# A change to a kernel

A Trainium2 kernel in Tile. Each change is traced through the code before it is run; then its result is given, and at the end why.

## The inputs

From the reference program:

~~~python
D_MODEL = 1024
BATCH = 1
SEQ = 512
DEPTH = 1
CHUNK = 64
POOL_WIDTH = D_MODEL // 2
POOL_GROUPS = 4
POOL_GROUP_DIM = POOL_WIDTH // POOL_GROUPS
POOL_WINDOWS = (2, 4, 8, 16)
CONV_WIDTH = D_MODEL // 2
CONV_K = 31
D_FF = 4 * D_MODEL
IN_COLS = POOL_WIDTH + 2 * CONV_WIDTH + 2 * D_MODEL
EPS = 1e-6
DEPTH_2 = 2
N_A_LAYERS = DEPTH_2 // 2
N_B_LAYERS = DEPTH_2 - N_A_LAYERS
A_HEADS = 8
A_DK = 128
A_DV = 128
A_CONV = 4
A_CHUNK = 64
A_QK = A_HEADS * A_DK
A_V = A_HEADS * A_DV
A_IN = 2 * A_QK + 2 * A_V + 2 * A_HEADS
B_HEADS = 16
B_KV_HEADS = 4
B_GROUP = B_HEADS // B_KV_HEADS
B_DH = 64
B_WINDOW = 128
B_BLOCK = 128
FFN_DIM = 2816
FFN_CONV = 3
_drawn_inputs = setup_inputs
def setup_inputs(seed=0):
    out = dict(first_inputs(seed))
    for name, value in second_inputs(seed + 1).items():
        if name != "x":
            out[name + "_2"] = value
    return out
def setup_inputs(seed=0):
    import zlib
    import numpy as np
    out = dict(_drawn_inputs(seed))
    spreads = {}
    factors = {'conv_ln_b': 5.376,
     'a_onorm_2': 3.128,
     'kv_norm_2': 4.917,
     'kv_b_2': 5.575,
     'b_norm_2': 8.0,
     'b_b_q_2': 8.0,
     'b_b_o_2': 14.699,
     'f_conv_b_2': 4.492,
     'b_sinks_2': 8.0}
    for name, (base, spread) in spreads.items():
        noise = np.random.default_rng([zlib.crc32(name.encode()), seed]).standard_normal(out[name].shape)
        drawn = base * np.exp(spread * noise) if base else spread * noise
        out[name] = __import__('jax').numpy.asarray(drawn.astype(out[name].dtype))
    for name, factor in factors.items():
        out[name] = (out[name] * factor).astype(out[name].dtype)
    return out
~~~

## The kernel

This version passes the check below. Parts that the changes do not touch are left out, as marked.

~~~python
from contextlib import ExitStack
from itertools import chain, islice
import numpy as np
import concourse.bass as bass
import concourse.tile as tile
from concourse import mybir
from concourse._compat import with_exitstack
F32 = mybir.dt.float32
F32R = mybir.dt.float32r
I32 = mybir.dt.int32
AF = mybir.ActivationFunctionType
ALU = mybir.AluOpType
PSUM = bass.MemoryType.PSUM
P = 128
S = 512
D = 1024
NT = D // P
NB = S // P
Q = 32
ROWS = Q + 8
EPS = 1e-6
CONV_K = 31
WINDOWS = (2, 4, 8, 16)
FH = 2816
NH = FH // P
HEADS = 8
NEG = -1.0e30
def _stream(w, order=None):
    k, m = w.shape[0] // P, w.shape[1] // P
    t = w.reshape(k, P, m, P).transpose(2, 0, 1, 3)
    if order is not None:
        t = t[np.asarray(order)]
    t = t.reshape(k * m // 8, 8, P, P).transpose(0, 2, 1, 3)
    return np.ascontiguousarray(t.reshape(k * m // 8, P, 8 * P))
def _col(v):
    return v.reshape(-1, P).T
def _taps(w):
    k, c = w.shape
    return w.reshape(k, c // P, P).transpose(2, 1, 0).reshape(P, -1)
EARLY = 12
W_IN_ORDER = [c for j in range(4) for c in (4 + j, 8 + j)] + [
    c for j in range(8) for c in (12 + j, 20 + j)]
W_IN_ORDER[8 + EARLY:8 + EARLY] = range(4)
A_IN_ORDER = [c for h in range(8) for c in (8 + h, h, 16 + h)] + list(range(24, 32))
F_UP_ORDER = [c for j in range(NH) for c in (j, NH + j)]
HALVES = slice(0, S // 2), slice(S // 2, S)
SPLIT = 24
AHEAD = 7
VECS = {}
NA, NBB, NO = 13, 9, (12, 3)
XLEAD = 1
SD = 6, 11, 14
GROUP = 4
STAGES = ("mixer1", "mlp1", "delta", "ffn0", "attn", "ffn1", "final")
def _pack(i):
    f = {k: np.asarray(v) for k, v in i.items()}
    vecs = {
        "pool_scale": _col(f["pool_scale"][0]),
        "conv_w": _taps(f["conv_w"][0]),
# ... lines 60 to 70 left out
        "b_norm": _col(f["b_norm_2"][0]),
        "bq": _col(_qperm(f["b_b_q_2"][0])),
        "bo": _col(f["b_b_o_2"][0]),
        "f_norm0": _col(f["f_norm_2"][0]),
        "f_norm1": _col(f["f_norm_2"][1]),
# ... lines 76 to 94 left out
    wd = f["w_down"][0]
    a["w_down0"] = _stream(wd[:2048])
    a["w_down1"] = _stream(wd[2048:])
    cnt = np.zeros((P, 64), np.float32)
    for g, w in enumerate(WINDOWS):
        cnt[:, g * 16:g * 16 + w] = 1.0 / np.arange(1, w + 1, dtype=np.float32)
    a["cnt"] = cnt
    a["ident"] = np.eye(P, dtype=np.float32)
    w = f["a_w_in_2"][0]
    a["a_w_in"] = _stream(w[:, :4096], A_IN_ORDER)
    ba = np.zeros((D, P), np.float32)
    ba[:, :16] = w[:, 4096:]
    a["a_w_ba"] = _stream(ba)
    a["a_rows"] = np.ascontiguousarray(np.broadcast_to(
        np.concatenate([f["a_A_log_2"][0], f["a_dt_bias_2"][0]])[None], (P, 16)))
    wo = f["a_w_out_2"][0]
    a["a_w_out0"] = _stream(wo[:D // 2])
    a["a_w_out1"] = _stream(wo[D // 2:])
    for n in range(2):
        a[f"f_up{n}"] = _stream(f["f_w_up_2"][n], F_UP_ORDER)
        a[f"f_down{n}"] = _stream(f["f_w_down_2"][n])
    a["kw"] = _stream(f["kv_w_2"][:, :256])
    a["vw"] = np.ascontiguousarray(f["kv_w_2"][:, 256:].reshape(2, 4, P, 256).transpose(0, 2, 1, 3).reshape(2, P, 1024))
    a["vb"] = np.ascontiguousarray(np.broadcast_to(f["kv_b_2"][None, 256:], (P, 256)))
    a["wq"] = _stream(_qperm(f["b_w_q_2"][0]))
    a["wo"] = _stream(np.ascontiguousarray(_qperm(f["b_w_o_2"][0].T).T))
    so = _qperm(np.repeat(f["b_sinks_2"][0], 64))[::64]
    a["sinks"] = np.ascontiguousarray(np.broadcast_to(so[None], (P, 16)))
    dist = np.arange(P)[:, None] + P - np.arange(2 * P)[None, :]
    a["dist"] = np.where((dist >= 0) & (dist < P), -dist, NEG).astype(np.float32)
    i = np.arange(P)
    a["tri"] = (i[:, None] <= i[None, :]).astype(np.float32)
    a["negtri"] = np.where(i[:, None] <= i[None, :], 0.0, NEG).astype(np.float32)
    return a
def _qperm(w):
    idx = []
    for base in (0, 8):
        for j in range(4):
            for h in (base + j, base + 4 + j):
                idx.extend(range(h * 64, h * 64 + 64))
    return w[..., np.asarray(idx)]
class OutProj:
    LEAD = 3
    def __init__(self, net, src, xs, done):
        self.net, self.xs, self.done, self.k = net, xs, done, 0
        self.kt = len(xs)
        self.st = net.stream(src, self.kt)
        self.ps = None
    def grow(self, aux=0):
        self.ps = [self.net.acc() for _ in range(self.LEAD)] + [self.net.aux() for _ in range(aux)]
    def head(self, upto):
        if self.ps is None:
            self.grow()
        while self.k < upto:
            for m, ps in enumerate(self.ps):
                self.net.mm3(ps, self.st(m, self.k), self.xs[self.k], self.k == 0, self.k == self.kt - 1)
                yield
            self.k += 1
    def rest(self):
        for _ in self.head(self.kt):
            pass
        for m, ps in enumerate(self.ps):
            self.done(m, ps)
        for m in range(len(self.ps), NT):
            self.done(m, self.net.lin(self.st, m, self.xs))
class Net:
    def __init__(self, ctx, tc, a, out, stages):
        self.tc, self.nc, self.a, self.out, self.stages = tc, tc.nc, a, out, stages
        e = ctx.enter_context
        self.cp = e(tc.tile_pool(name="cp", bufs=1))
        self.wp = e(tc.tile_pool(name="wp", bufs=3))
        self.xp = e(tc.tile_pool(name="xp", bufs=NT))
        self.hp = e(tc.tile_pool(name="hp", bufs=52))
        self.ctx = ctx
        self.tp = e(tc.tile_pool(name="tp", bufs=6))
        self.sp = e(tc.tile_pool(name="sp", bufs=12))
        self.dp = e(tc.tile_pool(name="dp", bufs=4, space=bass.MemoryType.DRAM))
# ... lines 172 to 175 left out
        self.slot = 0
    def name(self, s):
        self.n += 1
        return f"{s}{self.n}"
    def const(self, src, dt=F32):
        t = self.cp.tile(list(src.shape), dt, name=self.name("c"))
        self.nc.sync.dma_start(out=t, in_=src)
        return t
    def hconst(self, src):
        t = self.hid()[:, :src.shape[1]]
        self.nc.sync.dma_start(out=t, in_=src)
        return t
    def hid(self, dt=F32):
        return self.hp.tile([P, S], dt, tag="hid", name=self.name("h"))
    def tmp(self, dt=F32):
        return self.tp.tile([P, S], dt, tag="tmp", name=self.name("t"))
    def small(self, w=NB):
        return self.sp.tile([P, w], F32, tag="sm", name=self.name("s"))
    def acc(self):
        return self.ps.tile([P, S], F32, tag="mm", name=self.name("m"))
    def aux(self):
        return self.pa.tile([P, S], F32, tag="aux", name=self.name("a"))
    def vec(self, name, j=0):
        if name is None:
            return self.first[:, j:j + 1]
        o, _ = VECS[name]
        return self.vecs[:, o + j:o + j + 1]
    def weights(self, src, cols=8 * P):
        nc = self.nc
        raw = self.wp.tile([P, 8 * P], F32, tag="wr", name=self.name("wr"), bufs=3)[:, :cols]
        wh = self.wp.tile([P, 8 * P], F32R, tag="wh", name=self.name("wh"))[:, :cols]
        wl = self.wp.tile([P, 8 * P], F32R, tag="wl", name=self.name("wl"))[:, :cols]
        p = self.tc.cur_priority
        self.marks.append(p)
        with self.tc.high_priority(offset=p - self.marks[max(0, len(self.marks) - self.lead)]):
            nc.sync.dma_start(out=raw, in_=src)
            nc.scalar.copy(out=wh, in_=raw)
            nc.vector.tensor_tensor(out=wl, in0=raw, in1=wh.bitcast(F32), op=ALU.subtract)
        return wh, wl
    def later(self, step):
        p = self.tc.cur_priority
        self.slot = max(self.slot, p) + step
        return self.tc.high_priority(offset=p - self.slot)
    def stream(self, src, kt, units=()):
        units = dict(enumerate(units))
        def block(m, k):
            b = m * kt + k
            u, o = divmod(b, 8)
            if u not in units:
                units[u] = self.weights(src[u])
            wh, wl = units[u]
            return wh[:, o * P:(o + 1) * P], wl[:, o * P:(o + 1) * P]
        return block
    def mm3(self, ps, w, x, start, stop):
        nc = self.nc
        nc.tensor.matmul(ps, lhsT=w[0], rhs=x[0], start=start, stop=False)
        nc.tensor.matmul(ps, lhsT=w[0], rhs=x[1], start=False, stop=False)
        nc.tensor.matmul(ps, lhsT=w[1], rhs=x[0], start=False, stop=stop)
    def lin_steps(self, st, m, xs, done):
        ps = self.acc()
        n = len(xs)
        for k in range(n):
            self.mm3(ps, st(m, k), xs[k], k == 0, k == n - 1)
            if k == n - 1:
                done(ps)
            yield
    def lin(self, st, m, xs):
        got = []
        for _ in self.lin_steps(st, m, xs, got.append):
            pass
        return got[0]
    @staticmethod
    def weave(*jobs):
        jobs = [[g, n, 0] for g, n in jobs]
        while jobs:
            j = min(jobs, key=lambda t: (t[2] + 0.5) / t[1])
            j[2] += 1
            if next(j[0], jobs) is jobs:
                jobs.remove(j)
    def split(self, src, hi, lo, scale=None):
        nc = self.nc
        if scale is None:
            nc.scalar.copy(out=hi, in_=src)
            nc.vector.tensor_tensor(out=lo, in0=src, in1=hi.bitcast(F32), op=ALU.subtract)
        else:
            nc.scalar.activation(out=hi, in_=src, func=AF.Copy, scale=scale)
            nc.vector.scalar_tensor_tensor(out=lo, in0=src, scalar=scale, in1=hi.bitcast(F32),
                                           op0=ALU.mult, op1=ALU.subtract)
        return hi, lo
    def xsplit(self, k, src, scale):
        hi = self.xp.tile([P, S], F32R, tag="xh", name=self.name("xh"))
        lo = self.xp.tile([P, S], F32R, tag="xl", name=self.name("xl"))
        return self.split(src, hi, lo, scale)
    def hsplit(self, src, scale=None):
        return self.split(src, self.hid(F32R), self.hid(F32R), scale)
    def rsqrt(self, v, e=None):
# ... lines 272 to 275 left out
        for _ in range(3):
# ... lines 277 to 286 left out
    def colsum(self, x):
        ps = self.aux()
        for b in range(NB):
            self.nc.tensor.matmul(ps[:, b:b + 1], lhsT=x[:, b * P:(b + 1) * P], rhs=self.ones[:, 0:1],
                                  start=True, stop=True)
        return ps[:, :NB]
    def bcast(self, y, copy=True):
# ... lines 294 to 298 left out
        ps = self.aux()
        nc.tensor.matmul(ps, lhsT=self.ones, rhs=dg, start=True, stop=True)
        if not copy:
            return ps
        R = self.tp.tile([P, S], F32, tag="R", name=self.name("R"), bufs=2)
        nc.scalar.copy(out=R, in_=ps)
        return R
    def sumsq(self, acc, src):
        nc = self.nc
        if acc is None:
            acc = self.tp.tile([P, S], F32, tag="sq", name=self.name("sq"), bufs=2)
            nc.scalar.activation(out=acc, in_=src, func=AF.Square)
            return acc
        t = self.tmp()
        nc.scalar.activation(out=t, in_=src, func=AF.Square)
        nc.vector.tensor_tensor(out=acc, in0=acc, in1=t, op=ALU.add)
        return acc
    def rms(self, acc, n, copy=True):
        v = self.small()
        self.nc.vector.tensor_scalar(out=v, in0=self.colsum(acc), scalar1=1.0 / n, scalar2=EPS,
                                     op0=ALU.mult, op1=ALU.add)
        y = self.rsqrt(v)
        return y, self.bcast(y, copy)
    def setup(self):
        nc, a = self.nc, self.a
        self.vecs = self.cp.tile(list(a["vecs"].shape), F32, name="vecs")
        self.x = [self.hid() for _ in range(NT)]
        self.first = self.cp.tile([P, NT], F32, name="first")
        nc.sync.dma_start(out=self.first, in_=a["first"])
        self.ahead = self.weights(a["w_in"][0])
        for k in range(NT):
            nc.sync.dma_start(out=self.x[k], in_=a["xT"][k])
            if k == XLEAD:
                self.marks = [self.tc.cur_priority] * self.lead
        nc.sync.dma_start(out=self.vecs, in_=a["vecs"])
        self.ident = self.const(a["ident"])
        self.cnt = self.const(a["cnt"])
        self.ones = self.cp.tile([P, P], F32, name="ones")
        nc.gpsimd.memset(self.ones, 1.0)
        self.mean = self.cp.tile([P, P], F32, name="mean")
        nc.gpsimd.memset(self.mean, 1.0 / S)
    def prenorm(self, gain):
        sq, xs = None, []
        for k in range(NT):
            xs.append(self.xsplit(k, self.x[k], self.vec(gain, k)))
        for k in range(NT):
            sq = self.sumsq(sq, self.x[k])
        return xs, self.rms(sq, D)
    def lin_split(self, st, kt, xs, done):
        blocks = [(m, k) for m in range(NT) for k in range(kt)]
        mixed = blocks[-SPLIT][0] if blocks[-SPLIT][1] else None
        ps = {}
        def step(m, k, c):
            key = m, c.start if m == mixed else 0
            if key not in ps:
                ps[key] = self.acc()
            x = xs[k]
            self.mm3(ps[key][:, c], st(m, k), (x[0][:, c], x[1][:, c]), k == 0, k == kt - 1)
            if k == kt - 1:
                done(m, ps[key], c)
        for m, k in blocks[:-SPLIT]:
            for c in HALVES if m == mixed else (slice(0, S),):
                step(m, k, c)
        for c in HALVES:
# ... lines 363 to 365 left out
    def fold(self, sq, src, c, first):
        nc = self.nc
        if first:
            nc.scalar.activation(out=sq[:, c], in_=src, func=AF.Square)
            return
        t = self.tmp()
        nc.scalar.activation(out=t[:, c], in_=src, func=AF.Square)
        nc.vector.tensor_tensor(out=sq[:, c], in0=sq[:, c], in1=t[:, c], op=ALU.add)
    def half_rms(self, sq, i):
        nc = self.nc
        ps, h = self.aux(), S // 2
# ... lines 377 to 388 left out
    def begin(self, gain, heads=()):
# ... lines 390 to 395 left out
        R = []
# ... lines 397 to 400 left out
        xs = [(self.xp.tile([P, S], F32R, tag="xh", name=self.name("xh")),
               self.xp.tile([P, S], F32R, tag="xl", name=self.name("xl"))) for _ in range(NT)] if gain else []
# ... lines 403 to 418 left out
    def mixer1(self):
        nc, a = self.nc, self.a
        xs, (_, R) = self.prenorm(None)
        st = self.stream(a["w_in"], NT, [self.ahead])
# ... lines 423 to 440 left out
        def gate(j):
            pg = self.lin(st, 8 + j + (4 if j >= EARLY else 0), xs)
            t = self.hid()
            nc.vector.tensor_tensor(out=t, in0=pg, in1=R, op=ALU.mult)
            nc.scalar.activation(out=t, in_=t, func=AF.Sigmoid)
            gates.append(t)
        for j in range(EARLY):
            gate(j)
        pooled = []
        for g, w in enumerate(WINDOWS):
            pu = self.lin(st, 8 + EARLY + g, xs)
            u, m = self.hid(), self.tmp()
            nc.vector.tensor_tensor(out=u, in0=pu, in1=R, op=ALU.mult)
            cur, sh = u, 1
            while sh < w:
                nxt = self.tmp()
                nc.gpsimd.tensor_copy(out=nxt[:, :sh], in_=cur[:, :sh])
                nc.vector.tensor_tensor(out=nxt[:, sh:], in0=cur[:, sh:], in1=cur[:, :S - sh], op=ALU.add)
                cur, sh = nxt, sh * 2
            nc.vector.scalar_tensor_tensor(out=m, in0=cur, scalar=1.0 / w, in1=u, op0=ALU.mult, op1=ALU.subtract)
            nc.vector.tensor_tensor(out=m[:, :w], in0=cur[:, :w], in1=self.cnt[:, g * 16:g * 16 + w], op=ALU.mult)
            nc.vector.tensor_tensor(out=m[:, :w], in0=m[:, :w], in1=u[:, :w], op=ALU.subtract)
            pooled.append(self.hsplit(m))
        for j in range(EARLY, 16):
            gate(j)
        wh, wl = self.weights(a["pool_w"], 4 * P)
        mixed = []
        for g in range(4):
            ps = self.acc()
            self.mm3(ps, (wh[:, g * P:(g + 1) * P], wl[:, g * P:(g + 1) * P]), pooled[g], True, True)
            mixed.append(self.hsplit(ps, self.vec("pool_scale", g)))
        M = self.aux()
        for j, c in enumerate(conv):
            nc.tensor.matmul(M, lhsT=self.mean, rhs=c, start=j == 0, stop=j == 3)
        sq = None
        for c in conv:
            nc.vector.tensor_tensor(out=c, in0=c, in1=M, op=ALU.subtract)
            sq = self.sumsq(sq, c)
        _, R2 = self.rms(sq, S)
        act = []
        for j, c in enumerate(conv):
            nc.vector.tensor_tensor(out=c, in0=c, in1=R2, op=ALU.mult)
            nc.scalar.activation(out=c, in_=c, func=AF.Silu, scale=self.vec("ln_g", j), bias=self.vec("ln_b", j))
            act.append(self.hsplit(c))
        st = self.stream(a["w_pool_out"], 4)
        for j in range(NT):
            ps = self.lin(st, j, mixed)
            nc.vector.tensor_tensor(out=gates[2 * j], in0=ps, in1=gates[2 * j], op=ALU.mult)
        st = self.stream(a["w_conv_out"], 4)
        merged = []
        for j in range(NT):
# ... lines 492 to 494 left out
            nc.vector.tensor_tensor(out=t, in0=t, in1=gates[2 * j], op=ALU.add)
            merged.append(self.hsplit(t))
        st = self.stream(a["w_o"], NT)
        sq = self.tp.tile([P, S], F32, tag="sq", name=self.name("sq"), bufs=2)
        ys = [self.hid() for _ in range(NT)]
        def done(m, ps, c):
            self.fold(sq, ps[:, c], c, m == 0)
            nc.scalar.activation(out=ys[m][:, c], in_=ps[:, c], func=AF.Copy, scale=self.vec("g_mix_post", m))
        self.carry = self.lin_split(st, NT, merged, done), sq, ys
    def mlp1(self):
        nc, a = self.nc, self.a
        st = self.stream(a["w_up"], NT)
        xs, (_, R), pss = self.begin("g_mlp_pre", [(st, m) for m in range(3)])
# ... lines 508 to 522 left out
        sq = self.tp.tile([P, S], F32, tag="sq", name=self.name("sq"), bufs=2)
        def done(m, ps, c):
            t = part[m][:, c]
            nc.vector.tensor_tensor(out=t, in0=ps[:, c], in1=t, op=ALU.add)
            self.fold(sq, t, c, m == 0)
            nc.scalar.activation(out=t, in_=t, func=AF.Copy, scale=self.vec("g_mlp_post", m))
# ... lines 529 to 531 left out
    def sized(self, w, tag, bufs, dt=F32):
        return self.sp.tile([P, w], dt, tag=tag, name=self.name(tag), bufs=bufs)
    def conv4(self, ps, R, c, u=None):
# ... lines 535 to 546 left out
    def blk(self, t, b):
        return t[:, b * P:(b + 1) * P]
    def transpose4(self, src):
        ps = self.aux()
        for b in range(NB):
            self.nc.tensor.transpose(self.blk(ps, b), self.blk(src, b), self.ident)
        return ps
    def c4(self, t):
        return t[:, :P].rearrange("p (b c) -> p b c", c=Q)
    def quads(self):
        for q in range(0, P, Q):
            yield slice(q, q + Q)
    def mm4(self, lhs, rhs, k=slice(0, P), m=slice(0, P), n=slice(0, P)):
        ps = self.aux()
        o = slice(0, m.stop - m.start)
        for b in range(NB):
            self.nc.tensor.matmul(self.blk(ps, b)[o, n], lhsT=self.blk(lhs, b)[k, m], rhs=self.blk(rhs, b)[k, n],
                                  start=True, stop=True)
        return ps
    def rep(self, t, p=slice(0, P)):
        return t[p].unsqueeze(1).to_broadcast([p.stop - p.start, NB, t.shape[1]])
    def v4(self, t):
        return t[:, :S].rearrange("p (b c) -> p b c", c=P)
    def spill(self, t):
        d = self.dp.tile([P, S], F32, tag="spill", name=self.name("spill"), bufs=8)
        self.nc.sync.dma_start(out=d, in_=t)
        return d
    def unspill(self, d):
        t = self.hid()
        self.nc.sync.dma_start(out=t, in_=d)
        return t
    def delta_scalars(self, ps, y):
        nc, a = self.nc, self.a
        V, A = nc.vector, nc.scalar
        col = lambda n: self.cp.tile([P, NB, n], F32, name=self.name("d"))
# ... lines 582 to 588 left out
        V.tensor_scalar(out=t, in0=ba[:, :, 0:8], scalar1=-1.0, scalar2=80.0, op0=ALU.mult, op1=ALU.min)
        A.activation(out=t, in_=t, func=AF.Exp)
        V.tensor_scalar(out=t, in0=t, scalar1=1.0, scalar2=None, op0=ALU.add)
        V.reciprocal(out=beta, in_=t)
        rows = self.const(a["a_rows"])
        na = self.cp.tile([P, 8], F32, name="na")
        A.activation(out=na, in_=rows[:, 0:8], func=AF.Exp)
        yield
        z, e, u, c, sp = col(8), col(8), col(8), col(8), col(8)
        V.tensor_tensor(out=z, in0=ba[:, :, 8:16], in1=self.rep(rows[:, 8:16]), op=ALU.add)
        A.activation(out=e, in_=z, func=AF.Abs)
        A.activation(out=e, in_=e, func=AF.Exp, scale=-1.0)
        V.tensor_scalar(out=u, in0=e, scalar1=1.0, scalar2=None, op0=ALU.add)
        V.scalar_tensor_tensor(out=c, in0=u, scalar=-1.0, in1=e, op0=ALU.add, op1=ALU.subtract)
        V.reciprocal(out=sp, in_=u)
        V.tensor_tensor(out=c, in0=c, in1=sp, op=ALU.mult)
        A.activation(out=u, in_=u, func=AF.Ln)
        V.scalar_tensor_tensor(out=sp, in0=z, scalar=0.0, in1=u, op0=ALU.max, op1=ALU.add)
        V.tensor_tensor(out=sp, in0=sp, in1=c, op=ALU.subtract)
        g = col(8)
        V.scalar_tensor_tensor(out=g, in0=sp, scalar=-1.0, in1=self.rep(na), op0=ALU.mult, op1=ALU.mult)
        yield
        ps = self.aux()
# ... lines 612 to 619 left out
        A.activation(out=egl, in_=gl, func=AF.Exp)
        A.activation(out=egc, in_=gc, func=AF.Exp)
        V.tensor_tensor(out=ekl, in0=gl, in1=gc, op=ALU.subtract)
        A.activation(out=ekl, in_=ekl, func=AF.Exp)
        V.tensor_scalar(out=neg, in0=egc, scalar1=-1.0, scalar2=None, op0=ALU.mult)
# ... lines 625 to 630 left out
        A.copy(out=rows[0:ROWS], in_=pr[0:ROWS])
        lo = slice(Q, ROWS)
        V.tensor_tensor(out=rows[lo], in0=pr[lo], in1=rows[lo].bitcast(F32), op=ALU.subtract)
        ngc = col(8)
        V.tensor_scalar(out=ngc, in0=gc, scalar1=-1.0, scalar2=None, op0=ALU.mult)
        self.d = dict(ngc=ngc, beta=beta, egc=egc, ekl=ekl, egl=egl, neg=neg, rows=rows)
    def decay(self, h):
        pg = self.aux()
        self.nc.tensor.matmul(pg, lhsT=self.blk(self.sel[h // 4], h % 4), rhs=self.d["rows"], start=True, stop=False)
        self.nc.tensor.matmul(pg, lhsT=self.identr, rhs=self.negtri, start=False, stop=True)
        E = self.hid()
        for b in range(NB):
            self.nc.scalar.activation(out=self.blk(E, b), in_=self.blk(pg, b), func=AF.Exp,
                                      bias=self.d["ngc"][:, b, h:h + 1])
        return E
    def delta_fill(self, st, xs, R, start):
        for u in range(start, 3 * HEADS):
            yield from self.lin_steps(st, u, xs, lambda ps, u=u: self.projected(u, ps, R))
        yield from self.delta_gate(st, range(HEADS), xs, R)
    def projected(self, u, ps, R, scaled=None):
        h, i = divmod(u, 3)
        self.heads[h]["kqv"[i]] = self.conv4(ps, R, (8, 0, 16)[i] + h, scaled)
    def delta_a(self, h):
        nc, d, s = self.nc, self.d, self.heads[h]
        V, A = nc.vector, nc.scalar
# ... lines 656 to 660 left out
        A.copy(out=kT, in_=pk)
# ... lines 662 to 666 left out
        V.tensor_scalar(out=v, in0=ss, scalar1=EPS, scalar2=None, op0=ALU.add)
# ... lines 668 to 670 left out
        A.copy(out=vT, in_=self.transpose4(s["v"]))
# ... lines 672 to 683 left out
        E = self.decay(h)
        self.heads[h] = dict(E=E, k=s["k"], kd=kT, vb=vT, q=s["q"], x=x, z=z, rk=rk, rq=r[:, 4:8])
        yield
    def delta_b(self, h):
        nc, s = self.nc, self.heads[h]
        V = nc.vector
        LT, E = self.hid(), s["E"]
# ... lines 691 to 708 left out
    def delta_solve(self, g):
        nc = self.nc
        V = nc.vector
        src, dst = self.scr[g]
        n, m, h = GROUP * 4 * NB, Q // 2, S // Q
        L, W = [self.hid(), self.hid()], self.hid()
# ... lines 715 to 744 left out
        TT = self.hid()
# ... lines 746 to 749 left out
    def delta_merge(self, g):
        nc = self.nc
        V, A, T = nc.vector, nc.scalar, nc.tensor
# ... lines 753 to 757 left out
        at = lambda i: (hs[i // NB], i % NB)
        TTc, Tc, M = self.inv[g], self.hid(), self.hid()
        V.transpose(out=Tc, in_=TTc)
# ... lines 761 to 778 left out
        A.copy(out=M[q[1]], in_=p[q[0]])
        V.tensor_copy(out=M[q[3]], in_=p[q[2]])
# ... lines 781 to 804 left out
        def left(h, i, p):
            s, b = at(h * NB + i)
            T.matmul(p[top, i], lhsT=self.v4(s["LT"])[top, b, bot], rhs=T64[h // 2][top, i], start=True, stop=True)
        def right(h, i, p):
            s, b = at(h * NB + i)
            T.matmul(p[bot, i], lhsT=Ms[h][bot, i], rhs=s["t4"][bot, b, bot], start=True, stop=True)
        for h in range(0, GROUP + 2, 2):
# ... lines 812 to 817 left out
            if h < GROUP:
                M = self.hid()
# ... lines 820 to 825 left out
    def delta_c(self, h):
        nc, d, s = self.nc, self.d, self.heads[h]
        V, A = nc.vector, nc.scalar
        O = s["q"]
        state = None
        for n in range(NB):
            B = lambda t: self.blk(s[t], n)
# ... lines 833 to 860 left out
    def delta_d(self, h):
        nc, s = self.nc, self.heads[h]
        V, A = nc.vector, nc.scalar
        O = s["q"]
# ... lines 865 to 867 left out
        V.tensor_scalar(out=c, in0=s["rq"], scalar1=P ** -0.5, scalar2=None, op0=ALU.mult)
        V.tensor_tensor(out=t, in0=c, in1=c, op=ALU.mult)
        V.tensor_tensor(out=t, in0=t, in1=so, op=ALU.mult)
        V.tensor_scalar(out=t, in0=t, scalar1=1.0 / P, scalar2=EPS, op0=ALU.mult, op1=ALU.add)
        r = self.rsqrt(t)
        V.tensor_tensor(out=r, in0=r, in1=c, op=ALU.mult)
# ... lines 874 to 877 left out
        A.copy(out=oT, in_=self.transpose4(O))
        yield
        self.heads[h] = oT
    def delta_gate(self, st, hs, xs, R):
        nc = self.nc
        for h in hs:
            def done(ps, h=h):
                g, t = self.tmp(), self.hid()
                nc.vector.tensor_tensor(out=g, in0=ps, in1=R, op=ALU.mult)
                nc.scalar.activation(out=t, in_=g, func=AF.Silu)
                self.gates[h] = t
            yield from self.lin_steps(st, 24 + h, xs, done)
    def delta_begin(self):
        nc, a = self.nc, self.a
        A = nc.scalar
        st = self.stream(a["a_w_in"], NT)
        xs, (y, R), pss = self.begin("a_norm", [(self.stream(a["a_w_ba"], NT), 0), (st, 0), (st, 1)])
        bar = self.hid()
        A.copy(out=bar[0:16, :], in_=pss[0][0:16, :])
        ps = self.aux()
        us = [self.hid() for _ in range(AHEAD)]
        def scaled(u, p):
            nc.vector.tensor_tensor(out=us[u], in0=p, in1=R, op=ALU.mult)
# ... lines 901 to 903 left out
        self.identr = self.cp.tile([P, P], F32R, name="identr")
        A.copy(out=self.identr, in_=self.ident)
# ... lines 906 to 914 left out
        def scalars():
            for b in range(NB):
                nc.tensor.transpose(ps[:, b * 16:(b + 1) * 16], bar[0:16, b * P:(b + 1) * P], self.ident[0:16, 0:16])
            yield from self.delta_scalars(ps, y)
        def more():
            for u in range(2, AHEAD):
                yield from self.lin_steps(st, u, xs, lambda p, u=u: scaled(u, p))
        self.weave((more(), NT * (AHEAD - 2)), (scalars(), 5))
        self.inv = [None] * (HEADS // GROUP)
        self.scr = [[self.dp.tile([GROUP, NB, 4, Q, Q], F32, tag="scr", name=self.name("scr")) for _ in range(2)]
# ... lines 925 to 929 left out
    def delta(self):
        nc, a = self.nc, self.a
        V, A = nc.vector, nc.scalar
        if self.begun is None:
            self.delta_begin()
        st, xs, R = self.begun
        self.gates = [None] * HEADS
        os = [None] * HEADS
        def gated(hs):
            for h in hs:
                t = self.gates[h]
                V.tensor_tensor(out=t, in0=t, in1=self.heads[h], op=ALU.mult)
                os[h] = self.hsplit(t, self.vec("a_onorm"))
                yield
        def done(j, ps):
            V.tensor_tensor(out=self.x[j], in0=ps, in1=self.x[j], op=ALU.add)
        def unit(u):
            if u < 3 * HEADS:
                return self.lin_steps(st, u, xs, lambda ps: self.projected(u, ps, R))
            return self.delta_gate(st, [u - 3 * HEADS], xs, R)
        def first():
            so = self.stream(self.a["a_w_out0"], NT // 2)
            for m in range(NT):
                yield from self.lin_steps(so, m, os[:4], lambda ps, m=m: done(m, ps))
# ... lines 954 to 956 left out
        K = lambda n: (chain(*(unit(next(kqv)) for _ in range(n))), n * NT)
        G = lambda n: (chain(*(unit(next(gate)) for _ in range(n))), n * NT)
        H = lambda n: (islice(half, n), n)
# ... lines 960 to 963 left out
        C = lambda h: (c(h), 11)
        D = lambda *hs: (chain(*(self.delta_d(h) for h in hs)), 2 * len(hs))
        A = lambda *jobs: (chain(*jobs), sum(5 if j.__name__ == "delta_a" else 2 for j in jobs))
# ... lines 967 to 987 left out
        for _ in gated(range(4, 6)):
            pass
        out.xs = os[4:]
        out.grow(3)
        w((out.head(2), 12), D(6, 7))
        for _ in gated(range(6, 8)):
            pass
        out.xs = os[4:]
        out.rest()
    def ffn(self, i):
        nc, a = self.nc, self.a
        V, A = nc.vector, nc.scalar
        xs, (_, R) = self.prenorm(f"f_norm{i}")
        st = self.stream(a[f"f_up{i}"], NT)
        hs = []
        def conv3(ps, c, tag):
            u, y = self.tmp(), self.tmp()
            w = [self.vec(f"f_conv{i}", 3 * c + t) for t in range(3)]
            V.tensor_tensor(out=u, in0=ps, in1=R, op=ALU.mult)
            A.activation(out=y, in_=u, func=AF.Identity, scale=w[2], bias=self.vec(f"f_b{i}", c))
            for d in range(1, 3):
                V.scalar_tensor_tensor(out=y[:, d:], in0=u[:, :S - d], scalar=w[2 - d], in1=y[:, d:],
                                       op0=ALU.mult, op1=ALU.add)
            return y
        for j in range(NH):
            g = conv3(self.lin(st, 2 * j, xs), j, "g")
            A.activation(out=g, in_=g, func=AF.Silu)
            u = conv3(self.lin(st, 2 * j + 1, xs), NH + j, "u")
            V.tensor_tensor(out=u, in0=u, in1=g, op=ALU.mult)
            hs.append(self.hsplit(u))
        st = self.stream(a[f"f_down{i}"], NH)
        if i:
            sq = self.tp.tile([P, S], F32, tag="sq", name=self.name("sq"), bufs=2)
            def done(m, ps, c):
                x = self.x[m][:, c]
                V.tensor_tensor(out=x, in0=ps[:, c], in1=x, op=ALU.add)
                self.fold(sq, x, c, m == 0)
            self.carry = self.lin_split(st, NH, hs, done), sq
            return
        for j in range(NT):
            ps = self.lin(st, j, hs)
            V.tensor_tensor(out=self.x[j], in0=ps, in1=self.x[j], op=ALU.add)
    def attn(self):
        nc, a = self.nc, self.a
        V, A, T = nc.vector, nc.scalar, nc.tensor
        kx = [self.hsplit(self.x[k], self.vec("kv_norm", k)) for k in range(NT)]
        xs, (y, R) = self.prenorm("b_norm")
        st = self.stream(a["kw"], NT)
# ... lines 1036 to 1047 left out
        for b in range(NB):
            ps = self.acc()[:, :256]
            for k in range(NT):
# ... lines 1051 to 1053 left out
                T.matmul(ps, lhsT=x0, rhs=w[1], start=False, stop=False)
                T.matmul(ps, lhsT=x1, rhs=w[0], start=False, stop=k == NT - 1)
            t = self.hid()[:, :256]
            V.scalar_tensor_tensor(out=t, in0=ps, scalar=y[:, b:b + 1], in1=vb, op0=ALU.mult, op1=ALU.add)
            v.append(t)
        def bias(i):
            t = self.hid()
            for hh in range(2):
                h = 8 * (i // 4) + (i % 4) + 4 * hh
                A.activation(out=t[:, hh * 256:(hh + 1) * 256], in_=dist, func=AF.Copy,
                             scale=float(np.float32(2.0 ** (-8.0 * (h + 1) / 16))))
            return t
        def keys(t):
            got = []
            for hh in range(2):
                own = slice(64 * hh, 64 * hh + 64)
                hi, lo = self.hid(F32R), self.hid(F32R)
                for r in (slice(0, 64), slice(64, P)):
                    A.copy(out=hi[r], in_=t[own])
                for r in (slice(0, 64), slice(64, P)):
                    V.tensor_tensor(out=lo[r], in0=t[own], in1=hi[own].bitcast(F32), op=ALU.subtract)
                got.append((hi, lo))
            return got
        st = self.stream(a["wq"], NT)
        self.pairs = [None] * NT
        os = [None] * NT
        def done(j, ps):
            V.scalar_tensor_tensor(out=self.x[j], in0=ps, scalar=self.vec("bo", j), in1=self.x[j],
                                   op0=ALU.add, op1=ALU.add)
        out = OutProj(self, a["wo"], os, done)
        for i in range(NT + 2):
            jobs = []
            if i < NT:
                jobs.append((self.attn_q(st, i, xs, R), 8))
            if 0 <= i - 1 < NT:
                if i % 4 == 1:
                    kk = keys(kT[i // 4])
                jobs.append((self.attn_a(i - 1, kk, bias(i - 1), sinks), NA))
            if 0 <= i - 2 < NT:
                jobs.append((self.attn_b(i - 2, v, os), NBB))
            if i >= NT:
                jobs.append((out.head(6 if i == NT else 7), NO[0] if i == NT else NO[1]))
            self.weave(*jobs)
        out.rest()
    def attn_q(self, st, j, xs, R):
        V, A = self.nc.vector, self.nc.scalar
        def done(ps):
            q, b = self.tmp(), self.vec("bq", j)
            V.tensor_tensor(out=q, in0=ps, in1=R, op=ALU.mult)
            top, bot = slice(0, 64), slice(64, P)
            self.pairs[j] = self.hid(F32R), self.hid(F32R)
            for t, own, other in zip(self.pairs[j], (top, bot), (bot, top)):
                A.activation(out=t[own], in_=q[own], func=AF.Identity, bias=b[own])
                V.scalar_tensor_tensor(out=t[other], in0=q[own], scalar=b[own], in1=t[own].bitcast(F32),
                                       op0=ALU.add, op1=ALU.subtract)
        return self.lin_steps(st, j, xs, done)
    def attn_a(self, j, kt, bias, sinks):
        nc, q = self.nc, self.pairs[j]
        V, A, T = nc.vector, nc.scalar, nc.tensor
        m, den, es = self.small(8), self.small(8), self.small(8)
        s = [self.hid() for _ in range(NB)]
        for b2 in range(0, NB, 2):
            p = [self.aux(), self.aux()]
            for b in (b2, b2 + 1):
                lo = 0 if b else P
                for hh in range(2):
                    for t in range(2):
                        T.matmul(p[hh][:, (b - b2) * 256 + lo:(b - b2) * 256 + 256], lhsT=self.blk(q[hh], b),
                                 rhs=kt[hh][t][:, (b - 1) * P + lo:(b + 1) * P], start=t == 0, stop=t == 1)
            yield
            for b in (b2, b2 + 1):
                lo = 0 if b else P
                for hh in range(2):
                    c = slice(256 * hh + lo, 256 * hh + 256)
                    V.tensor_tensor_reduce(out=s[b][:, c], in0=p[hh][:, (b - b2) * 256 + lo:(b - b2) * 256 + 256],
                                           in1=bias[:, c], scale=1.0, scalar=NEG, op0=ALU.add, op1=ALU.max,
                                           accum_out=m[:, 2 * b + hh:2 * b + hh + 1])
                yield
        sk = sinks[:, 2 * j:2 * j + 2].unsqueeze(1).to_broadcast([P, NB, 2])
        m4, e4 = (t.rearrange("p (b c) -> p b c", c=2) for t in (m, es))
        V.tensor_tensor(out=m4, in0=m4, in1=sk, op=ALU.max)
        V.tensor_tensor(out=e4, in0=sk, in1=m4, op=ALU.subtract)
        V.tensor_scalar(out=m, in0=m, scalar1=-1.0, scalar2=None, op0=ALU.mult)
        A.activation(out=es, in_=es, func=AF.Exp)
        yield
        for b in range(NB):
            lo = 0 if b else P
            for hh in range(2):
                i = 2 * b + hh
                c = slice(256 * hh + lo, 256 * hh + 256)
                A.activation(out=s[b][:, c], in_=s[b][:, c], func=AF.Exp, bias=m[:, i:i + 1],
                             accum_out=den[:, i:i + 1])
            yield
        V.tensor_tensor(out=den, in0=den, in1=es, op=ALU.add)
        V.reciprocal(out=den, in_=den)
        yield
        self.pairs[j] = (s, den)
    def attn_b(self, j, v, os):
        nc = self.nc
        V, A, T = nc.vector, nc.scalar, nc.tensor
        s, den = self.pairs[j]
        po, w = self.aux(), [None] * NB
        def turn(b):
            pt, w[b] = self.aux(), self.tmp()
            for hh in range(2):
                for kb in range(0 if b else 1, 2):
                    c = slice(256 * hh + P * kb, 256 * hh + P * kb + P)
                    T.transpose(pt[:, c], s[b][:, c], self.ident)
            if b:
                A.copy(out=w[b], in_=pt)
            else:
                for hh in range(2):
                    c = slice(256 * hh + P, 256 * hh + 2 * P)
                    A.copy(out=w[b][:, c], in_=pt[:, c])
        turn(0)
        yield
        for b in range(NB):
            if b < NB - 1:
                turn(b + 1)
                yield
            for hh in range(2):
                kv = 2 * (j // 4) + hh
                o = po[:, b * P + hh * 64:b * P + hh * 64 + 64]
                for kb in range(0 if b else 1, 2):
                    c = slice(256 * hh + P * kb, 256 * hh + P * kb + P)
                    T.matmul(o, lhsT=w[b][:, c], rhs=v[b - 1 + kb][:, kv * 64:kv * 64 + 64],
                             start=kb == (0 if b else 1), stop=kb == 1)
            yield
        O = self.hid()
        V.tensor_tensor(out=O.rearrange("p (i c) -> p i c", c=64), in0=po.rearrange("p (i c) -> p i c", c=64),
                        in1=den.unsqueeze(2).to_broadcast([P, 8, 64]), op=ALU.mult)
        yield
        os[j] = self.hsplit(self.transpose4(O))
        yield
    def ffn0(self):
        self.ffn(0)
    def ffn1(self):
        self.ffn(1)
    def final(self):
        nc = self.nc
        steps, sq = self.carry
        self.carry = None
        next(steps)
        for i, c in enumerate(HALVES):
            next(steps, None)
            R = self.half_rms(sq, i)
            for k in range(0, NT, 4):
                t = self.wp.tile([P, 8 * P], F32, tag="wr", name=self.name("o"), bufs=3)
                t = t.rearrange("p (k s) -> p k s", s=S // 2)
                for j in range(4):
                    nc.vector.scalar_tensor_tensor(out=t[:, j], in0=self.x[k + j][:, c], scalar=self.vec("final", k + j),
                                                   in1=R, op0=ALU.mult, op1=ALU.mult)
                    if j % 2:
                        nc.sync.dma_start(out=self.out[k + j - 1:k + j + 1, :, c].rearrange("k p s -> p k s"),
                                          in_=t[:, j - 1:j + 1])
    def run(self):
        self.setup()
        for group in (("mixer1", "mlp1"), ("delta",), ("ffn0",), ("attn",), ("ffn1", "final")):
# ... lines 1212 to 1215 left out
            pool = self.tc.tile_pool
# ... lines 1217 to 1225 left out
@with_exitstack
def net(ctx: ExitStack, tc: tile.TileContext, a, out, stages=STAGES):
    Net(ctx, tc, a, out, stages).run()
def kernel(**inputs):
# ... lines 1230 to 1234 left out
    for name, v in packed.items():
        arrays["in_" + name] = v
        aps[name] = nc.dram_tensor("in_" + name, v.shape, mybir.dt.from_np(v.dtype), kind="ExternalInput").ap()
    out = nc.dram_tensor("out_0", (NT, P, S), F32, kind="ExternalOutput").ap()
# ... lines 1239 to 1244 left out
~~~

## The check

Each version is built for the chip and then run in the instruction-level simulator with its race detector on. The run must end, and the outputs must be finite and agree with the reference within bounds. A version can fail by a data race, a semaphore race, a deadlock, NaN or inf, wrong values, a read of memory that it has not written, or a refusal by the build. The simulator fills memory that was never written with NaN and refuses most reads of bytes that still belong to an earlier tile. Tile gives a tile its slot at its first write; tiles of one tag take their slots in the order in which the code first writes them, while other ready work may be reordered; a deadlock over slots is found when the kernel is built.

## Change 1, to the kernel above

~~~diff
--- before.py
+++ after.py
@@ -47,7 +47,7 @@
 SPLIT = 24
 AHEAD = 7
 VECS = {}
-NA, NBB, NO = 13, 9, (12, 3)
+NA, NBB = 14, 7
 XLEAD = 1
 SD = 6, 11, 14
 GROUP = 4
@@ -150,6 +150,13 @@
                 self.net.mm3(ps, self.st(m, self.k), self.xs[self.k], self.k == 0, self.k == self.kt - 1)
                 yield
             self.k += 1
+    def widen(self, n):
+        m0, new = len(self.ps), [self.net.aux() for _ in range(n)]
+        for k in range(self.k):
+            for m, ps in enumerate(new):
+                self.net.mm3(ps, self.st(m0 + m, k), self.xs[k], k == 0, False)
+                yield
+        self.ps += new
     def rest(self):
         for _ in self.head(self.kt):
             pass
@@ -335,8 +342,6 @@
         self.cnt = self.const(a["cnt"])
         self.ones = self.cp.tile([P, P], F32, name="ones")
         nc.gpsimd.memset(self.ones, 1.0)
-        self.mean = self.cp.tile([P, P], F32, name="mean")
-        nc.gpsimd.memset(self.mean, 1.0 / S)
     def prenorm(self, gain):
         sq, xs = None, []
         for k in range(NT):
@@ -471,10 +476,10 @@
             mixed.append(self.hsplit(ps, self.vec("pool_scale", g)))
         M = self.aux()
         for j, c in enumerate(conv):
-            nc.tensor.matmul(M, lhsT=self.mean, rhs=c, start=j == 0, stop=j == 3)
+            nc.tensor.matmul(M, lhsT=self.ones, rhs=c, start=j == 0, stop=j == 3)
         sq = None
         for c in conv:
-            nc.vector.tensor_tensor(out=c, in0=c, in1=M, op=ALU.subtract)
+            nc.vector.scalar_tensor_tensor(out=c, in0=M, scalar=-1.0 / S, in1=c, op0=ALU.mult, op1=ALU.add)
             sq = self.sumsq(sq, c)
         _, R2 = self.rms(sq, S)
         act = []
@@ -1091,8 +1096,10 @@
                 jobs.append((self.attn_a(i - 1, kk, bias(i - 1), sinks), NA))
             if 0 <= i - 2 < NT:
                 jobs.append((self.attn_b(i - 2, v, os), NBB))
-            if i >= NT:
-                jobs.append((out.head(6 if i == NT else 7), NO[0] if i == NT else NO[1]))
+            if i == NT:
+                jobs.append((out.head(6), 18))
+            if i > NT:
+                jobs.append((chain(out.widen(2), out.head(7)), 17))
             self.weave(*jobs)
         out.rest()
     def attn_q(self, st, j, xs, R):
@@ -1146,44 +1153,45 @@
             yield
         V.tensor_tensor(out=den, in0=den, in1=es, op=ALU.add)
         V.reciprocal(out=den, in_=den)
-        yield
-        self.pairs[j] = (s, den)
+        for b in range(NB):
+            lo = 0 if b else P
+            for hh in range(2):
+                r, t = den[:, 2 * b + hh:2 * b + hh + 1], s[b][:, 256 * hh + lo:256 * hh + 256]
+                if hh:
+                    A.activation(out=t, in_=t, func=AF.Copy, scale=r)
+                else:
+                    V.tensor_scalar(out=t, in0=t, scalar1=r, scalar2=None, op0=ALU.mult)
+            if b % 2:
+                yield
+        self.pairs[j] = s
     def attn_b(self, j, v, os):
         nc = self.nc
         V, A, T = nc.vector, nc.scalar, nc.tensor
-        s, den = self.pairs[j]
-        po, w = self.aux(), [None] * NB
+        s = self.pairs[j]
+        po = self.aux()
+        w = self.tp.tile([P, 2, 2 * NB - 1, P], F32, tag="pT", name=self.name("pT"), bufs=1)
         def turn(b):
-            pt, w[b] = self.aux(), self.tmp()
+            pt = self.aux()
+            p4 = pt.rearrange("p (h k c) -> p h k c", h=2, k=2)
+            lo = 0 if b else 1
             for hh in range(2):
-                for kb in range(0 if b else 1, 2):
-                    c = slice(256 * hh + P * kb, 256 * hh + P * kb + P)
-                    T.transpose(pt[:, c], s[b][:, c], self.ident)
-            if b:
-                A.copy(out=w[b], in_=pt)
-            else:
-                for hh in range(2):
-                    c = slice(256 * hh + P, 256 * hh + 2 * P)
-                    A.copy(out=w[b][:, c], in_=pt[:, c])
-        turn(0)
-        yield
-        for b in range(NB):
-            if b < NB - 1:
-                turn(b + 1)
-                yield
+                for kb in range(lo, 2):
+                    T.transpose(p4[:, hh, kb], s[b][:, 256 * hh + P * kb:256 * hh + P * kb + P], self.ident)
+            A.copy(out=w[:, :, 2 * b - 1 + lo:2 * b + 1], in_=p4[:, :, lo:])
+        def values(b):
+            n = 2 if b < NB - 1 else 1
             for hh in range(2):
                 kv = 2 * (j // 4) + hh
-                o = po[:, b * P + hh * 64:b * P + hh * 64 + 64]
-                for kb in range(0 if b else 1, 2):
-                    c = slice(256 * hh + P * kb, 256 * hh + P * kb + P)
-                    T.matmul(o, lhsT=w[b][:, c], rhs=v[b - 1 + kb][:, kv * 64:kv * 64 + 64],
-                             start=kb == (0 if b else 1), stop=kb == 1)
+                T.matmul(po[64 * hh:64 * hh + 64, b * P:(b + n) * P], lhsT=v[b][:, kv * 64:kv * 64 + 64],
+                         rhs=w[:, hh, 2 * b:2 * b + n], start=b % 2 == 0, stop=b % 2 == 1)
+        for b in range(NB):
+            turn(b)
             yield
-        O = self.hid()
-        V.tensor_tensor(out=O.rearrange("p (i c) -> p i c", c=64), in0=po.rearrange("p (i c) -> p i c", c=64),
-                        in1=den.unsqueeze(2).to_broadcast([P, 8, 64]), op=ALU.mult)
-        yield
-        os[j] = self.hsplit(self.transpose4(O))
+        yield
+        for b in (0, 2, 1, 3):
+            values(b)
+        yield
+        os[j] = self.hsplit(po)
         yield
     def ffn0(self):
         self.ffn(0)
~~~

### Trace

1. Hunks in order.
- h1: `NA, NBB` become 14, 7; `NO` is removed. These are weave weights.
- h2: new `OutProj.widen(n)`: n "aux" PSUM tiles, `mm3` over k < `self.k`, appended to `self.ps`.
- h3: the `mean` tile and its GpSimd memset are removed.
- h4: `M` uses `self.ones`; the subtraction becomes `c = M*(-1/S) + c` on VectorE.
- h5: trip i = 8 weaves `out.head(6)`; trip i = 9 weaves `chain(out.widen(2), out.head(7))`.
- h6a: `attn_a` scales `s[b]` by `den` on VectorE (hh=0) and ScalarE (hh=1); `pairs[j] = s`.
- h6b: `attn_b` gets tile `w`, tag "pT", [128, 2, 7, 128] fp32, bufs=1; `po` becomes the transposed output; `O` and `transpose4` are removed.

2. h1. `weave` removes a job only when its generator is exhausted, so the weights shape the interleave and drop no work. `attn_a` yields 6+1+4+2 = 13 times, and the tail call makes 14. `attn_b` yields 4+1+1+1 = 7.

3. h3, h4. `M*(-1/512) + c` equals the old `c - M/512`; 1/512 is a power of two. One tensor input is in PSUM, which is legal. The only printed use of `self.mean` is the replaced line. `ones` is written in `setup` before this read. The GpSimd memset that goes away guarded only `mean`.

4. h6a. `den` column `2*b+hh` is written by `accum_out` for all 8 columns, then `+es` and the reciprocal. The slice `256*hh+lo : 256*hh+256` is the range the Exp wrote; for b=0 it is 128..255 and 384..511. Rows of `s[b]` are queries and `r` is a [128,1] fp32 per-partition scalar, legal as `scale` and as `scalar1`. The old code scaled output rows by the same column. `self.pairs[j] = s` runs on the exhausting call inside the same weave, one trip before `attn_b(j)` reads it.

5. h6b, `turn`. Slot range `2*b-1+lo : 2*b+1`:
- b=0, lo=1: slot 0 gets kb=1 (query block 0, key block 0).
- b=1: slots 1, 2 get (q1, k0), (q1, k1).
- b=2: slots 3, 4 get (q2, k1), (q2, k2).
- b=3: slots 5, 6 get (q3, k2), (q3, k3).
All 7 slots are written for both hh. For b=0 the copy reads `p4[:, :, 1:]`, only what the transposes wrote.

6. `values`. `rhs=w[:, hh, 2*b:2*b+n]`:
- b=0: slots 0, 1 with `v[0]`, columns 0..255.
- b=1: slots 2, 3 with `v[1]`, columns 128..383.
- b=2: slots 4, 5 with `v[2]`, columns 256..511.
- b=3: slot 6 with `v[3]`, columns 384..511.
Each slot meets its own key block, and each query block lands in its own columns. `lhsT` is [128 keys, 64], so M=64 at partition 0 or 64. The output is [hh*64+d, query], the layout `transpose4(O)` gave before. Both operands are fp32; N ≤ 256 fits the bank.

7. Does the order (0, 2, 1, 3) with two starts in one bank lose a partial sum? The Trainium skill, "PSUM — Partial Sum Buffer", states that a first matmul clears the written-bits, not the data, of the whole 2 KiB bank on the quadrants it writes, and that a later matmul without the flag adds where the bit is set and overwrites where it is clear. `po` is [128, 512] fp32, one bank. For hh=0, quadrants 0 and 1:
- `values(0)`, start=True: clears the bits, writes columns 0..255, sets those bits.
- `values(2)`, start=True: clears the bits of the whole bank, including 0..255, writes 256..511, sets those.
- `values(1)`, start=False, columns 128..383: bits on 128..255 are clear, so (q1, k1) overwrites (q1, k0). Columns 256..383 add correctly.
- `values(3)`, start=False, columns 384..511: bits set, adds correctly.
hh=1 writes quadrants 2 and 3, independent of hh=0, and repeats the same sequence.

8. Can anything restore those bits? The Trainium skill, "TensorE: Matmul & The Clock Gate", states that matmuls start and end in program order. All eight matmuls write the one tile `po` and are issued with no yield between them, so no other matmul writes that bank in between. If `values(2)` were moved ahead of `values(0)`, the start of `values(0)` would clear 256..511 instead, and blocks 2 and 3 would lose a term. With both starts ahead of `values(1)`, which overlaps both, one group always loses. Query block 1 (tokens 128..255) drops the contribution of key block 0 for all 16 heads.

9. Is the loss large? `dist` admits key distances 0..127, so query row r of block 1 has 127-r of its 128 keys in block 0. Early rows lose almost all of their attention output, while `den` still counts those keys. The values stay finite, since every column of `po` is written before `hsplit(po)` reads it. They flow through `wo` into `self.x` and on to the output.

10. Does the builder refuse the flags first? `values(0)` opens a group with stop=False, `values(2)` opens another in the same region, and `values(1)` spans both. The Trainium skill, "PSUM — Partial Sum Buffer", says such a clash gives wrong numbers and no error on the chip; it does not say whether the builder checks for it.

11. h5, reads of `os`. Trip 8: `head(6)` needs `os[0..5]`, set by `attn_b(5)` in trip 7. Trip 9: `widen(2)` runs k = 0..5 for m = 3, 4 (12 steps), then `head(7)` runs k = 6 for five tiles (5 steps), 17 in all; `os[6]` comes from trip 8. `rest` adds k = 7 with stop, calls `done` for m = 0..4 and `lin` for 5..7. Each widened tile starts at k == 0 in its own bank. Weight unit u equals m, since `b = m*8+k`.

12. Slots in trip 9. Five weight units (m = 0..4) stay live until k = 7, each holding a "wh" and a "wl" tile. `self.wp` is opened with `bufs=3`, and `LEAD = 3` matches it. Does unit 3 wait on unit 0, which is released only after k = 7, which `widen` precedes? The passing `delta` calls `out.grow(3)` with six outputs, but there kt = 4, so `b = m*4+k` spans three units: within 3 slots. Here unit 3's first "wh" write needs a slot held by units 0..2, whose last reads are k = 7 in `rest`. Those matmuls write `acc` tiles and need `os[7]` from `attn_b(7)`, which does not depend on unit 3. Other ready work may be reordered, so the scheduler can run k = 6, 7 for m = 0..2 first, free the slots, and then write units 3 and 4. The lines of `run` that reopen pools are left out.

13. "aux" in trip 9: `po`, one `pt` and two widened tiles, which take slots only at first write, after a weight slot frees. The pool depth is in lines left out. "pT" adds 2·7·128·4 = 7168 bytes per partition; the SBUF total cannot be formed.

14. Weighing. A build refusal for space or for the flags, or a slot deadlock from step 12, would come earlier but is not shown by the printed lines. By the rule cited in step 7, the overwrite is certain on every schedule. The forecast is finite but wrong values in tokens 128..255.

Verdict before the run: it gives wrong values (chance of passing: 6 in 100).

### Result

The version deadlocked.

~~~text
DeadlockException: Deadlock detected!
Tile wh2181_12593 (needed by I-12596, InstTensorCopy from kernel.py::219) is waiting for a slot of tag 'wh' of pool 'wp' (bufs=3); all of that tag's slots are held by wh2151_12426, wh2166_12458, wh2169_12469.
Tile wr2199_12744 (needed by I-12747, InstDMACopy from kernel.py::218) is waiting for a slot of tag 'wr' of pool 'wp' (bufs=3); all of that tag's slots are held by wr2180_12592, wr2186_12607, wr2195_12712.
If the tiles on a line above must be live at the same time, raise bufs= for their tag or give some of them another tag.
  line 1247, in kernel: with tile.TileContext(nc) as tc:
~~~

## Trying a fix

The wh line names wh2181, unit 3's first tile, waiting for units 0..2: wh2151, wh2166, wh2169. Those stay live until k = 7, which needs os[7]. Step 12 lets that work run first, but weave's first step in trip 9 is widen, with its aux write for m = 3; attn_b(7)'s pt is written later on the same tag. So pt waits behind the widened tile, that tile on unit 3, unit 3 on os[7]. The wr line follows: wr2180, wr2186, wr2195 cannot be split, so wr2199 waits. widen in h5 set this off. Five units need ten tiles live; wh and wl hold six. After attn_q(7) the eight xh and eight xl slots are idle and can hold units 3 and 4 without more space. Step 7's lost group also needs closing per query block.

~~~diff
--- before.py
+++ after.py
@@ -138,4 +138,5 @@
     def __init__(self, net, src, xs, done):
         self.net, self.xs, self.done, self.k = net, xs, done, 0
+        self.src = src
         self.kt = len(xs)
         self.st = net.stream(src, self.kt)
@@ -153,4 +154,15 @@
     def widen(self, n):
         m0, new = len(self.ps), [self.net.aux() for _ in range(n)]
+        net, narrow, wide = self.net, self.st, {}
+        for m in range(m0, m0 + n):
+            raw = net.wp.tile([P, 8 * P], F32, tag="wr", name=net.name("wr"), bufs=3)
+            net.nc.sync.dma_start(out=raw, in_=self.src[m])
+            wide[m] = [net.xsplit(0, raw[:, o:o + S], None) for o in (0, S)]
+        def block(m, k):
+            if m not in wide:
+                return narrow(m, k)
+            hi, lo = wide[m][k // 4]
+            return net.blk(hi, k % 4), net.blk(lo, k % 4)
+        self.st = block
         for k in range(self.k):
             for m, ps in enumerate(new):
@@ -1180,9 +1192,11 @@
             A.copy(out=w[:, :, 2 * b - 1 + lo:2 * b + 1], in_=p4[:, :, lo:])
         def values(b):
-            n = 2 if b < NB - 1 else 1
+            lo = 0 if b else 1
             for hh in range(2):
                 kv = 2 * (j // 4) + hh
-                T.matmul(po[64 * hh:64 * hh + 64, b * P:(b + n) * P], lhsT=v[b][:, kv * 64:kv * 64 + 64],
-                         rhs=w[:, hh, 2 * b:2 * b + n], start=b % 2 == 0, stop=b % 2 == 1)
+                for kb in range(lo, 2):
+                    T.matmul(po[64 * hh:64 * hh + 64, b * P:(b + 1) * P],
+                             lhsT=v[b - 1 + kb][:, kv * 64:kv * 64 + 64],
+                             rhs=w[:, hh, 2 * b - 1 + kb], start=kb == lo, stop=kb == 1)
         for b in range(NB):
             turn(b)
~~~

Units 3 and 4 take four xh and four xl slots, freed by attn_q(7), so the widened tiles no longer wait on os[7]. Three wh and wl slots remain for units 0..2, and SBUF does not grow. Each values group now ends before the next start in its bank, so no open sum loses its bits. The aux depth, left out, must cover two widened tiles plus pt, then po. Other risks are left-out pool lines and pT's space. Chance of passing: 80 in 100.

The patched version passed the check.

The run confirms that the build no longer deadlocks and the values agree; the patched version was not run on a chip. The patch cures the fault and keeps `widen(2)`. It gives up the early loads of `weights` for units 3 and 4, and the eight `values` matmuls, six of 256 columns and two of 128, become 14 of 128 columns. Step 7's group "needs closing per query block" is too strict: a start only on the first matmul of each `hh`, with a stop only on its last, would do. The `values` hunk was not tested alone.

## Why change 1 failed

Tile's rule decides the case: tiles of one tag are first written in code order, so a free "aux" slot does not let `pt` pass the widened tile. Data dependencies alone show no cycle; the order within "aux" closes it. Before the change `LEAD = 3` matched the three slots of 'wh', and `head` wrote only `acc` tiles, so `attn_b(7)` could always reach `os[7]`.

On a chip. The build stops while the instructions are being ordered, so no program exists and nothing reaches a chip.

The trace in hindsight. Step 12 counted five live units against `bufs=3`, then dismissed them: "`os[7]` from `attn_b(7)`, which does not depend on unit 3". It followed data dependencies only and assumed free reordering. Step 13 said the widened tiles "take slots only at first write, after a weight slot frees", without applying the first-write order within the "aux" tag. Running `weave` for trip 9 with weights 7 and 17 would have shown the order, and with it a cycle whatever the depth of the "aux" pool. Step 14's "not shown by the printed lines" was therefore false for the slot deadlock, which comes at the build, before any values.

The counts in steps 2, 5, 6, 9 and 11 hold. The overwrite of step 7 follows the PSUM rule it cites, but no run tested it alone. The patched version does not have it, because each query block's sum is complete before the next start on its quadrants.

To carry over. When a change keeps more tiles of one tag live than its `bufs`, do not count on reordering to free a slot until the release chain has been traced through every other tag. Run the interleave by hand and check whether a tile that the release needs is first written after a same-tag tile that waits on the blocked slot.
